# A change to a kernel

A Trainium2 kernel in Tile. Each change is traced through the code before it is run; then its result is given, and at the end why.

## The inputs

From the reference program:

~~~python
D_MODEL = 1024
BATCH = 1
SEQ = 256
DEPTH = 2
HEAD_DIM = 64
SB_HEADS = 8
MOBA_HEADS = 8
SB_WIDTH = SB_HEADS * HEAD_DIM
MOBA_WIDTH = MOBA_HEADS * HEAD_DIM
SB_Q_BLOCK = 128
MOBA_BLOCK = 256
MOBA_TOPK = 3
MOBA_Q_CHUNK = 128
ROPE_THETA = 500000.0
ROPE_DIM = HEAD_DIM // 4
D_FF = -(-8 * D_MODEL // (3 * 256)) * 256
DEEPNORM_ALPHA = (2 * DEPTH) ** 0.25
DEEPNORM_BETA = (8 * DEPTH) ** -0.25
LN_EPS = 1e-5
IN_COLS = 3 * SB_WIDTH + 3 * MOBA_WIDTH + 2 * D_MODEL
kernel_name = "hybrid_stickbreaking_moba_swiglu_deepnorm"
_drawn_inputs = setup_inputs
def setup_inputs(seed: int = 0) -> dict:
    key = jax.random.key(seed)
    ks = jax.random.split(key, 12)
    nrm = lambda k, shape, s: jax.random.normal(k, shape, jnp.float32) * s
    L = DEPTH
    return {
        "x": jax.random.normal(ks[0], (BATCH, SEQ, D_MODEL), jnp.float32),
        "w_in": nrm(ks[1], (L, D_MODEL, IN_COLS), D_MODEL ** -0.5),
        "w_branch_sb": nrm(ks[2], (L, SB_WIDTH, D_MODEL), SB_WIDTH ** -0.5),
        "w_branch_moba": nrm(ks[3], (L, MOBA_WIDTH, D_MODEL), MOBA_WIDTH ** -0.5),
        "w_out": nrm(ks[4], (L, D_MODEL, D_MODEL), D_MODEL ** -0.5 * DEEPNORM_BETA),
        "ln_mix_g": 1.0 + nrm(ks[5], (L, D_MODEL), 0.02),
        "ln_mix_b": nrm(ks[6], (L, D_MODEL), 0.02),
        "w_ffn_gate": nrm(ks[7], (L, D_MODEL, D_FF), D_MODEL ** -0.5),
        "w_ffn_up": nrm(ks[8], (L, D_MODEL, D_FF), D_MODEL ** -0.5),
        "w_ffn_down": nrm(ks[9], (L, D_FF, D_MODEL), D_FF ** -0.5 * DEEPNORM_BETA),
        "ln_ffn_g": 1.0 + nrm(ks[10], (L, D_MODEL), 0.02),
        "ln_ffn_b": nrm(ks[11], (L, D_MODEL), 0.02),
    }
def setup_inputs(seed=0):
    import zlib
    import numpy as np
    out = dict(_drawn_inputs(seed))
    spreads = {}
    factors = {}
    for name, (base, spread) in spreads.items():
        noise = np.random.default_rng([zlib.crc32(name.encode()), seed]).standard_normal(out[name].shape)
        drawn = base * np.exp(spread * noise) if base else spread * noise
        out[name] = __import__('jax').numpy.asarray(drawn.astype(out[name].dtype))
    for name, factor in factors.items():
        out[name] = (out[name] * factor).astype(out[name].dtype)
    return out
~~~

## The kernel

This version passes the check below. Parts that the changes do not touch are left out, as marked.

~~~python
from contextlib import ExitStack
import concourse.bass as bass
import concourse.tile as tile
from concourse import mybir
from concourse._compat import with_exitstack
F32 = mybir.dt.float32
F32R = mybir.dt.float32r
AF = mybir.ActivationFunctionType
OP = mybir.AluOpType
AX = mybir.AxisListType
PSUM = bass.MemoryType.PSUM
P = 128
DEPTH = 2
D = 1024
S = 256
KC = D // P
DH = 64
WIDTH = 512
NPAIR = 4
D_FF = 2816
NFC = D_FF // P
ROPE = 16
THETA = 500000.0
ALPHA = (2 * DEPTH) ** 0.25
EPS = 1e-5
# ... lines 26 to 31 stand in the diff
        self.t = self.act_t = self.dve_t = self.pool_t = 0.0
        self.sides = []
        self.busy = False
    def act(self, e, n, f, *args, **kw):
        f(*args, **kw)
        self.act_t = max(self.act_t, e) + n / 1200.0 + ACT_FIXED
        return self.act_t + HOP
    def dve(self, e, n, f, *args, **kw):
        f(*args, **kw)
        self.dve_t = max(self.dve_t, e) + n / 960.0 + DVE_FIXED
        return self.dve_t + HOP
    def pool(self, e, f, *args, **kw):
        f(*args, **kw)
        self.pool_t = max(self.pool_t, e) + 0.3
        return self.pool_t + HOP
    def add(self, gen, due=0.0, last=False):
        side = [gen, due]
        self.sides.insert(len(self.sides) if last or not self.sides else len(self.sides) - 1, side)
        return side
    def _step(self, side):
# ... lines 52 to 54 left out
        except StopIteration:
            self.sides.remove(side)
        self.busy = False
    def tick(self):
        if self.busy:
            return
        for side in list(self.sides):
            while side in self.sides and side[1] <= self.t:
                self._step(side)
    def start(self, gen):
        side = self.add(gen)
        if not self.busy:
            self._step(side)
        return side
    def finish(self, sides):
        left = [s for s in sides if s in self.sides]
        while left:
            side = min(left, key=lambda s: s[1])
            self._step(side)
            left = [s for s in left if s in self.sides]
class WeightStream:
# ... lines 76 to 85 stand in the diff
        return [slice(i * c, (i + 1) * c) for i in range(n)]
    def load(self, upto):
        while self.loaded < min(upto, self.total):
# ... lines 89 to 95 stand in the diff
            self.loaded += 1
    def line(self):
        nc, weave = self.nc, self.weave
# ... lines 99 to 105 stand in the diff
                yield weave.t + 0.2
                continue
# ... lines 108 to 115 stand in the diff
                e = weave.act(self.there[g], n, nc.scalar.copy, hi[:, sl], t[:, sl])
            if g - self.current > 0:
                yield e
            for sl in self._pieces(g):
                e = weave.dve(e, n, nc.vector.tensor_sub, lo[:, sl], t[:, sl], hi[:, sl].bitcast(F32))
# ... lines 121 to 135 stand in the diff
N_WARM = 7
LEAD = 2
BACKLOG = 0.37
HOP = 0.21
# ... lines 140 to 187 stand in the diff
    idle = unit("idle", [P, 512], F32R)
    nc.vector.memset(idle.bitcast(F32), 0.0)
    busy = bankC("busy", [P, 512])
    for i in range(N_WARM):
        nc.tensor.matmul(busy, idle[:, :P], idle, start=True, stop=True)
    def load_xT(t, ks):
        nc.sync.dma_start(xT_raw[t][:, ks, :], xT_in[:, t, ks, :])
    def split_xT(t, ks):
        n = (ks.stop - ks.start) * P
        hi = xT_hi[:, ks, t * P:(t + 1) * P]
        e = act(ws.dma_t, n, nc.scalar.copy, hi, xT_raw[t][:, ks, :])
        dve(e, n, nc.vector.tensor_sub, xT_lo[:, ks, t * P:(t + 1) * P], xT_raw[t][:, ks, :], hi.bitcast(F32))
    kcs = [slice(k, k + 2) for k in range(0, KC, 2)]
    ws.side = weave.add(ws.line(), last=True)
    load_xT(0, kcs[0])
    ws.load(1)
    load_xT(1, kcs[0])
    for i in range(1, 4):
        load_xT(0, kcs[i])
        ws.load(i + 1)
        load_xT(1, kcs[i])
    split_xT(0, kcs[0])
    ws.take(0)
    split_xT(1, kcs[0])
    for i in range(1, 4):
        split_xT(0, kcs[i])
        if i < 3:
            ws.take(i)
        split_xT(1, kcs[i])
    weave.t = 4.5
    def late_loads():
        nc.sync.dma_start(ident, ident_in)
        nc.sync.dma_start(rope, rope_in)
        nc.sync.dma_start(mask, mask_in)
        yield 60.0
        for t in range(2):
            nc.sync.dma_start(xs[t], x_in[t * P:(t + 1) * P, :])
    weave.add(late_loads(), 12.0)
    def mm(o, a, b, start, stop):
        nc.tensor.matmul(o, a, b, start=start, stop=stop)
        n = 1
        for d in b.shape[1:]:
            n *= d
        weave.t += max(n, 256) / 2400.0 + 0.002
    def mm3(o, s_hi, s_lo, m_hi, m_lo, start, stop):
        mm(o, s_hi, m_hi, start, False)
        mm(o, s_hi, m_lo, False, False)
        mm(o, s_lo, m_hi, False, stop)
        weave.tick()
    def transpose(o, a):
        nc.tensor.transpose(o, a, ident)
        weave.t += 0.11
    def pe_after(e):
        weave.t = max(weave.t, e)
    def pe_done():
        return weave.t + HOP
    def split_line(hi, lo, src, n, e):
        e = act(e, n, nc.scalar.copy, hi, src)
        yield e
        return dve(e, n, nc.vector.tensor_sub, lo, src, hi.bitcast(F32))
    def split_to(hi, lo, src, n):
        return weave.start(split_line(hi, lo, src, n, pe_done()))
    def tok_major(o, g, t, first, last, k0):
        hi, lo = ws.take(g)
        hi = hi.rearrange("p (k c) -> p k c", k=2)
        lo = lo.rearrange("p (k c) -> p k c", k=2)
        for k in range(2):
            ts = slice(t * P, (t + 1) * P)
            mm3(o, xT_hi[:, k0 + k, ts], xT_lo[:, k0 + k, ts], hi[:, k, :], lo[:, k, :],
                first and k == 0, last and k == 1)
    def both_tokens(name, g0, put):
        acc = [bankM(f"{name}{t}", [P, WIDTH]) for t in range(2)]
        order = ((0, 0), (1, 0), (0, 1), (1, 1), (0, 2), (0, 3)) if g0 == 0 else \
            ((0, 0), (0, 1), (0, 2), (1, 0), (1, 1), (0, 3))
# ... lines 262 to 268 stand in the diff
        hi, lo = ws.take(g)
        hi = hi.rearrange("p (k c) -> p k c", k=KC)
# ... lines 271 to 277 stand in the diff
        for c0, ps in o:
            cs = slice(c0, c0 + ps.shape[-1])
            mm3(ps, s_hi[:, ts], s_lo[:, ts], hi[:, cs], lo[:, cs], first, last)
    ROWS = [(slice(h * DH, (h + 1) * DH), slice((1 - h) * DH, (2 - h) * DH)) for h in range(2)]
    def stack_q(qs, src, n, c, e):
        for h, (a, b) in enumerate(ROWS):
# ... lines 284 to 305 stand in the diff
        a = small.tile([P, 8, ROPE], F32, tag="ra", name=f"{name}_ra{t}", bufs=1)
        b = small.tile([P, 8, ROPE], F32, tag="rb", name=f"{name}_rb{t}", bufs=1)
        cc = rope[:, t, 0, None, :].to_broadcast([P, 8, ROPE])
        s0 = rope[:, t, 1, None, :half].to_broadcast([P, 8, half])
        s1 = rope[:, t, 1, None, half:].to_broadcast([P, 8, half])
        mul = nc.vector.tensor_mul
        dve(e, P, mul, a, tmp[:, :, :ROPE], cc)
        dve(e, P // 2, mul, b[:, :, :half], tmp[:, :, half:ROPE], s0)
        dve(e, P // 2, mul, b[:, :, half:], tmp[:, :, :half], s1)
        e = dve(e, 2 * P, nc.vector.tensor_add, tmp[:, :, :ROPE], a, b)
        yield e + MARGIN
        tp = bankC(f"{name}_tp{t}", [P, NPAIR, P])
        flat = tmp.rearrange("p h d -> p (h d)")
        pe_after(e)
        for p in range(NPAIR):
# ... lines 321 to 424 stand in the diff
                   op0=OP.mult, op1=OP.add, accum_out=sum_out)
    def scale_shift(e, x, cols, sub, op, scale, g, b, e_scale):
        for c in cols:
            dve(e, c.stop - c.start, nc.vector.scalar_tensor_tensor, x[:, c], x[:, c], sub, g[:, c],
                op0=op, op1=OP.mult)
        for c in cols:
            e = dve(e_scale, c.stop - c.start, nc.vector.scalar_tensor_tensor, x[:, c], x[:, c], scale,
                    b[:, c], op0=OP.mult, op1=OP.add)
            yield c, e
    def norm_line(name, t, junk, gb):
        x = xs[t]
        st = small.tile([P, 2], F32, tag="st", name=f"{name}_st{t}")
        nmu = small.tile([P, 1], F32, tag="nmu", name=f"{name}_nmu{t}")
        ve = small.tile([P, 1], F32, tag="ve", name=f"{name}_ve{t}")
        e = pe_done()
        for h in range(2):
            e = residual(e, x, halves[h], junk[:, h, :], st[:, h:h + 1])
        e = dve(e, 16, nc.vector.tensor_scalar, nmu, st[:, 0:1], st[:, 1:2], -1.0 / D, op0=OP.add, op1=OP.mult)
        e2 = act(e, D + 100, nc.scalar.activation, junk, x.rearrange("p (h c) -> p h c", h=2), AF.Square,
                 bias=nmu, accum_out=ve)
        e2 = pool(e2, nc.gpsimd.tensor_scalar, ve, ve, 1.0 / D, EPS, op0=OP.mult, op1=OP.add)
        e2 = pool(e2, nc.gpsimd.tensor_tensor, ve, ve, mhalf, op=OP.pow)
        ends = [e for _, e in scale_shift(e, x, halves, nmu, OP.add, ve, *gb, e2)]
        for h in range(2):
            yield ends[h] + MARGIN
            tp = bankC(f"{name}_tp{t}{h}", [P, 4, P])
            pe_after(ends[h])
            for j in range(4):
                transpose(tp[:, j, :], x[:, (4 * h + j) * P:(4 * h + j + 1) * P])
            ks = slice(h * 4, (h + 1) * 4)
            ts = slice(t * P, (t + 1) * P)
            e = pe_done()
            yield e
            xT_ready[t] = yield from split_line(xT_hi[:, ks, ts], xT_lo[:, ks, ts], tp, 512, e)
    xT_ready = [0.0, 0.0]
    def last_norm(name, t, banks, gb, down):
        x = xs[t]
        st = small.tile([P, 3, 6], F32, tag="bn", name=f"{name}_bn{t}", bufs=1)
        mv = small.tile([P, 2], F32, tag="mv", name=f"{name}_mv{t}", bufs=1)
        ve = small.tile([P, 1], F32, tag="ve", name=f"{name}_ve{t}")
        cols = [slice(c0, c0 + ps.shape[-1]) for c0, ps in banks]
        if t == 0:
            down(banks)
        for i, (c0, ps) in enumerate(banks):
            if t == 1:
                down([(c0, ps)])
            residual(pe_done(), x, cols[i], ps)
            e = dve(0.0, cols[i].stop - c0, nc.vector.bn_stats, st[:, i, :], x[:, cols[i]])
        e = dve(e, 16, nc.vector.bn_aggr, mv, st[:, :len(banks), :])
        e2 = pool(e, nc.gpsimd.tensor_scalar, ve, mv[:, 1:2], EPS, None, op0=OP.add)
# ... lines 475 to 480 stand in the diff
            a = unit(f"ln{l}{i}{j}", [P, D])
            nc.sync.dma_start(a, ln_in[4 * l + 2 * i + j].partition_broadcast(P))
            tiles.append(a)
        return tiles
    norms = []
# ... lines 486 to 498 stand in the diff
            both_tokens(f"{L}pv", G, put_v)
            both_tokens(f"{L}pq", G + 4, put_q)
        else:
            for t in range(2):
                weave.finish(norms[:t + 1])
                pe_after(xT_ready[t])
                for j, put in enumerate((put_v, put_q)):
                    ps = bankM(f"{L}pvq{j}{t}", [P, WIDTH])
                    for i in range(4):
# ... lines 508 to 525 stand in the diff
            ps = bankM(f"{L}pg{c}", [P, 2, S])
# ... lines 527 to 553 stand in the diff
        for dst in waiting:
            act(0.0, 512, nc.scalar.activation, dst, dst, AF.Sigmoid)
        gb = load_gb(l, 0)
        m_t = [pair_tiles(f"{L}m{i}", [P, 4, S]) for i in range(2)]
        def m_parts(c):
            return m_t[c // 4][0][:, c % 4, :], m_t[c // 4][1][:, c % 4, :]
        for c in range(KC):
            g = G + 40 + c
            hi, lo = ws.take(g)
            hi = hi.rearrange("p (b k n) -> p b k n", b=2, k=4)
            lo = lo.rearrange("p (b k n) -> p b k n", b=2, k=4)
            ps = bankM(f"{L}pb{c}", [P, 2, S])
            for b, o in enumerate((o_sb, o_mb)):
# ... lines 567 to 590 stand in the diff
            e = dve(e, 256, nc.vector.tensor_mul, sg, sg, ps[:, 256:])
            yield e + MARGIN
            tp = bankC(name + "T", [P, 2, P])
            pe_after(e)
            for i in range(2):
                transpose(tp[:, i, :], sg[:, i * P:(i + 1) * P])
            ts = slice(t * P, (t + 1) * P)
            e = pe_done()
# ... lines 599 to 605 stand in the diff
            e = dve(e, S, nc.vector.tensor_mul, sg, sg, ps[:, 1, :])
            yield e
            yield from split_line(hi, lo, sg, S, e)
        sides = []
        for t in range(2):
            weave.finish(norms[:t + 1])
            pe_after(xT_ready[t])
            for j in range(2):
                ps = bankM(f"{L}pft{t}{j}", [P, 512])
                for i in range(4):
# ... lines 616 to 622 stand in the diff
            for b in range(2):
                feat_major(ps[:, b, :], G + 56 + 2 * c + b)
# ... lines 625 to 631 stand in the diff
                          (768, bankC(f"{L}pe2", [P, 512])[:, :256])])
        g = G + 100
# ... lines 634 to 647 stand in the diff
            else:
                last_norm(f"{L}b", t, banks[t], gb, down)
        weave.finish(norms[:1])
def _granules(a, l):
    import numpy as np
    def blk(wt, k0, nk, c0, n):
        return wt[k0 * P:(k0 + nk) * P, c0:c0 + n].reshape(nk, P, n).transpose(1, 0, 2)
    w_in, w_o = a["w_in"][l], a["w_out"][l]
    w_br = (a["w_branch_sb"][l], a["w_branch_moba"][l])
    w_g, w_u, w_d = a["w_ffn_gate"][l], a["w_ffn_up"][l], a["w_ffn_down"][l]
    gr = []
    for c0 in (1024, 1536):
        gr += [blk(w_in, 2 * i, 2, c0, 512) for i in range(4)]
    qk = [[blk(w_in, 0, KC, c0 + p * P, P) for c0 in (0, 512)] for p in range(NPAIR)]
    k_mb, v_mb = ([blk(w_in, 2 * i, 2, c0, 512) for i in range(4)] for c0 in (2048, 2560))
    gate = [[blk(w_in, 0, KC, c0 + c * P, P) for c0 in (3072, 4096)] for c in range(KC)]
    for part in (qk[0], k_mb, qk[1], v_mb, qk[2], gate[0], qk[3], *gate[1:]):
        gr += part
    for c in range(KC):
        gr.append(np.stack([blk(wb, 0, 4, c * P, P) for wb in w_br], axis=1))
    gr += [blk(w_o, c, 1, 0, D) for c in range(KC)]
# ... lines 669 to 671 left out
    for c in range(NTOK_FC, NFC):
        gr += [blk(m, 0, KC, c * P, P) for m in (w_g, w_u)]
    gr += [blk(w_d, c, 1, 0, D) for c in range(NFC)]
    assert len(gr) == NG_LAYER
    return [g.reshape(P, GCOLS) for g in gr]
def _constants():
# ... lines 678 to 681 left out
    sb = np.where(i[None, :] < i[:, None], f(0), f(NEG)).astype(f)
    mb = np.where(i[None, :] <= i[:, None], f(0), f(NEG)).astype(f)
    mask = np.stack([sb, mb], axis=1)
    inv_freq = f(THETA) ** (-np.arange(0, ROPE, 2, dtype=f) / f(ROPE))
    ang = np.arange(S, dtype=f)[:, None] * inv_freq[None, :]
# ... lines 687 to 689 left out
    return ident, mask, rope.astype(f)
_OUTS = [((1, S, D), "float32")]
def kernel(**inputs):
# ... lines 693 to 695 left out
    from concourse import mybir as _mybir
    from concourse.bass_utils import run_bass_kernel_spmd as _run
    a = {n: _np.asarray(v) for n, v in inputs.items()}
    x = a["x"].reshape(S, D)
    ident, mask, rope = _constants()
    named = {
        "w": _np.stack([g for l in range(DEPTH) for g in _granules(a, l)]),
        "xT": x.reshape(2, P, KC, P).transpose(3, 0, 2, 1),
        "x": x,
        "ln": _np.stack([a[n][l] for l in range(DEPTH)
                         for n in ("ln_mix_g", "ln_mix_b", "ln_ffn_g", "ln_ffn_b")]),
        "ident": ident, "mask": mask, "rope": rope,
# ... lines 708 to 710 left out
    for name, v in named.items():
        v = _np.ascontiguousarray(v)
        arrays[f"in_{name}_dram"] = v
        args.append(nc.dram_tensor(f"in_{name}_dram", v.shape, _mybir.dt.from_np(v.dtype), kind="ExternalInput").ap())
    outs = []
    for i, (shape, dtype) in enumerate(_OUTS):
        dt = _mybir.dt.from_np(_np.dtype(dtype))
        outs.append(nc.dram_tensor(f"out_{i}_dram", shape, dt, kind="ExternalOutput").ap())
# ... lines 719 to 722 left out
~~~

## The check

Each version is built for the chip and then run in the instruction-level simulator with its race detector on. The run must end, and the outputs must be finite and agree with the reference within bounds. A version can fail by a data race, a semaphore race, a deadlock, NaN or inf, wrong values, a read of memory that it has not written, or a refusal by the build. The simulator fills memory that was never written with NaN and refuses most reads of bytes that still belong to an earlier tile. Tile gives a tile its slot at its first write; tiles of one tag take their slots in the order in which the code first writes them, while other ready work may be reordered; a deadlock over slots is found when the kernel is built.

## Change 1, to the kernel above

~~~diff
--- before.py
+++ after.py
@@ -26,6 +26,8 @@
 NEG = -1e30
 GCOLS = 1024
 NG_LAYER = 122
+EARLY = [*range(8), 8, 14, 9, 15, *range(10, 14), 20, 24, 21, 25, *range(16, 20), 22, 23, *range(26, 40)]
+NACT = 13
 NTOK_FC = 4
 class Weave:
     def __init__(self):
@@ -76,10 +78,23 @@
     def __init__(self, nc, pool, w, total, weave):
         self.nc, self.pool, self.w, self.total, self.weave = nc, pool, w, total, weave
         self.loaded = self.split = 0
-        self.limit = NSPLIT - 1
+        self.done = -1
         self.current = 0
+        self.rings = [pool.tile([P, RING], F32R, name=n) for n in ("whi", "wlo")]
+        self._lay()
         self.dma_t = 1.7
         self.raw, self.parts, self.there, self.ready = {}, {}, {}, {}
+    def _lay(self):
+        self.place, self.after, there, c = [], [], [], 0
+        for g in range(self.total):
+            c += (shift(g % NG_LAYER) - c) % LINES
+            if c + GCOLS > RING:
+                c = shift(g % NG_LAYER)
+            hit = [m for m, b in there if b < c + GCOLS and c < b + GCOLS]
+            there = [(m, b) for m, b in there if m not in hit] + [(g, c)]
+            self.place.append(c)
+            self.after.append(max(hit, default=-1))
+            c += GCOLS
     def _pieces(self, g):
         n = 2 if g == 0 else 1
         c = GCOLS // n
@@ -89,7 +104,7 @@
             g = self.loaded
             t = self.pool.tile([P, GCOLS], F32, tag="raw", name=f"raw{g}", bufs=NRAW)
             for sl in self._pieces(g):
-                self.nc.sync.dma_start(t[:, sl], self.w[g, :, sl])
+                self.nc.sync.dma_start(t[:, sl], self.w[place(g), :, sl])
             self.raw[g] = t
             self.dma_t = max(self.dma_t, self.ready.get(g - NRAW, 0.0) + 0.5) + 1.46
             self.there[g] = self.dma_t + 1.0
@@ -99,7 +114,7 @@
         while self.split < self.total:
             g = self.split
             ahead = g - self.current
-            if g > self.limit:
+            if self.after[g] > self.done:
                 yield weave.t + 0.1
                 continue
             if ahead >= LEAD and max(weave.dve_t, weave.act_t) > weave.t + BACKLOG:
@@ -108,8 +123,7 @@
             self.load(g + NRAW)
             if ahead > 0:
                 yield self.there[g]
-            hi, lo = (self.pool.tile([P, GCOLS], F32R, tag=n, name=f"{n}{g}", bufs=NSPLIT)
-                      for n in ("whi", "wlo"))
+            hi, lo = (ring[:, self.place[g]:self.place[g] + GCOLS] for ring in self.rings)
             t = self.raw.pop(g)
             n = GCOLS // len(self._pieces(g))
             for sl in self._pieces(g):
@@ -121,15 +135,16 @@
             self.parts[g], self.ready[g] = (hi, lo), e
             self.split += 1
             self.load(g + 1 + NRAW)
-    def allow(self, g):
-        self.limit = max(self.limit, min(g, self.total - 1))
+    def used(self, g):
+        self.done = max(self.done, g)
     def take(self, g):
         self.current = max(self.current, g)
         while self.split <= g:
             self.weave._step(self.side)
         self.weave.t = max(self.weave.t, self.ready[g])
         return self.parts[g]
-HALF_LINE = 16
+LINES = 64
+RING = 10 * GCOLS + LINES
 NRAW = 4
 NSPLIT = 10
 HOLD = 8
@@ -140,48 +155,63 @@
 ACT_FIXED = 0.08
 DVE_FIXED = 0.06
 MARGIN = 0.29
-MB_GAP = 8.85
+MB_GAP = 16.0
+def place(g):
+    l, r = divmod(g, NG_LAYER)
+    return l * NG_LAYER + (EARLY[r] if r < len(EARLY) else r)
+def shift(r):
+    if 8 <= r < 12 or 16 <= r < 20 or 24 <= r < 40:
+        return 48
+    if 40 <= r < 48 or 64 <= r < 100:
+        return 16
+    return 0
 @with_exitstack
 def hybrid_trunk_kernel(ctx: ExitStack, tc: tile.TileContext, w, xT_in, x_in, ln_in,
                         ident_in, mask_in, rope_in, out):
     nc = tc.nc
+    big = ctx.enter_context(tc.tile_pool(name="big", bufs=1))
+    wpool = ctx.enter_context(tc.tile_pool(name="wpool", bufs=1))
+    acts = ctx.enter_context(tc.tile_pool(name="acts", bufs=NACT))
     const = ctx.enter_context(tc.tile_pool(name="const", bufs=1))
-    wpool = ctx.enter_context(tc.tile_pool(name="wpool", bufs=1))
-    acts = ctx.enter_context(tc.tile_pool(name="acts", bufs=11))
-    step = ctx.enter_context(tc.tile_pool(name="step", bufs=1))
-    acts2 = ctx.enter_context(tc.tile_pool(name="acts2", bufs=4))
-    step2 = ctx.enter_context(tc.tile_pool(name="step2", bufs=1))
-    work = ctx.enter_context(tc.tile_pool(name="work", bufs=3))
+    work = ctx.enter_context(tc.tile_pool(name="work", bufs=1))
     small = ctx.enter_context(tc.tile_pool(name="small", bufs=2))
     psM = ctx.enter_context(tc.tile_pool(name="psM", bufs=2, space=PSUM))
     psC = ctx.enter_context(tc.tile_pool(name="psC", bufs=2, space=PSUM))
-    psB = ctx.enter_context(tc.tile_pool(name="psB", bufs=2, space=PSUM))
+    psB = ctx.enter_context(tc.tile_pool(name="psB", bufs=1, space=PSUM))
     ctx.enter_context(tc.manual_schedule())
-    for pool_ in (step, step2):
-        nc.gpsimd.memset(pool_.tile([P, HALF_LINE], F32, name="fill"), 0.0)
-    def unit(name, shape, dt=F32, home=None):
-        return (home or acts).tile(shape, dt, tag="u4", name=name)
-    def pair_tiles(name, shape, home=None):
-        return tuple(unit(f"{name}_{n}", shape, F32R, home) for n in ("hi", "lo"))
+    def unit(name, shape, dt=F32):
+        return acts.tile(shape, dt, tag="u4", name=name)
+    def pair_tiles(name, shape):
+        return tuple(unit(f"{name}_{n}", shape, F32R) for n in ("hi", "lo"))
+    def small_work(name, shape):
+        return work.tile(shape, F32, tag="T", name=name, bufs=3)
+    def wide_work(name, dt=F32):
+        return work.tile([P, 4, 384], dt, tag="A", name=name, bufs=2)
     def bankM(name, shape):
         return psM.tile(shape, F32, tag="M", name=name)
     def bankC(name, shape):
         return psC.tile(shape, F32, tag="C", name=name)
-    def bankB(name, shape):
-        return psB.tile(shape, F32, tag="B", name=name)
+    def banksB(name):
+        return psB.tile([P, 4, 512], F32, tag="B", name=name)
     weave = Weave()
     ws = WeightStream(nc, wpool, w, DEPTH * NG_LAYER, weave)
     act, dve, pool = weave.act, weave.dve, weave.pool
     xT_raw = [unit(f"xT_raw{t}", [P, KC, P]) for t in range(2)]
+    big.tile([P, 32], F32, name="fill")
+    xT_hi = big.tile([P, KC, S], F32R, name="xT_hi")
+    xT_lo = big.tile([P, KC, S], F32R, name="xT_lo")
+    xs = [big.tile([P, D], F32, name=f"x{t}") for t in range(2)]
     ident = const.tile([P, P], F32, name="ident")
     rope = const.tile([P, 2, 2, ROPE], F32, name="rope")
-    xs = [const.tile([P, D], F32, name=f"x{t}") for t in range(2)]
-    xT_hi = const.tile([P, KC, S], F32R, name="xT_hi")
-    xT_lo = const.tile([P, KC, S], F32R, name="xT_lo")
+    sb_kl = const.tile([P, 2, 2, S], F32R, name="sb_kl")
+    ends = const.tile([P, 384], F32, name="ends")
     mask = const.tile([P, 2, P], F32, name="mask")
     zero = const.tile([P, 1], F32, name="zero")
     mhalf = const.tile([P, 1], F32, name="mhalf")
     warm = small.tile([P, 1], F32, tag="nmu", name="warm")
+    nc.gpsimd.memset(sb_kl.bitcast(F32), 0.0)
+    nc.gpsimd.memset(ends, 0.0)
+    nc.gpsimd.memset(ends[:, P - 1::2 * P], 1.0)
     nc.vector.memset(zero, 0.0)
     nc.vector.memset(mhalf, -0.5)
     nc.scalar.activation(warm, zero, AF.Sigmoid)
@@ -262,7 +292,7 @@
         for t, k in order + ((1, 2), (1, 3)):
             tok_major(acc[t], g0 + k, t, k == 0, k == 3, 2 * k)
             if t == 1:
-                ws.allow(g0 + k + NSPLIT)
+                ws.used(g0 + k)
             if k == 3:
                 put(t, acc[t])
     def feat_major(o, g):
@@ -271,7 +301,7 @@
         lo = lo.rearrange("p (k c) -> p k c", k=KC)
         for k in range(KC):
             mm3(o, hi[:, k, :], lo[:, k, :], xT_hi[:, k, :], xT_lo[:, k, :], k == 0, k == KC - 1)
-        ws.allow(g + NSPLIT)
+        ws.used(g)
     def token_out(o, g, t, s_hi, s_lo, first, last):
         hi, lo = ws.take(g)
         ts = slice(t * P, (t + 1) * P)
@@ -284,22 +314,20 @@
             e = act(e, n, nc.scalar.activation, qs[h][a], src[a], AF.Copy, scale=c)
         yield e
         for h, (a, b) in enumerate(ROWS):
-            dve(e, n, nc.vector.scalar_tensor_tensor, qs[h][b], src[a], c, qs[h][a].bitcast(F32),
-                op0=OP.mult, op1=OP.subtract)
+            e = dve(e, n, nc.vector.scalar_tensor_tensor, qs[h][b], src[a], c, qs[h][a].bitcast(F32),
+                    op0=OP.mult, op1=OP.subtract)
+        return e
     def twice_k(kh, kl, src, n, e):
         for h, (a, b) in enumerate(ROWS):
             e = act(e, n, nc.scalar.copy, kh[h][a], src[a])
         yield e
+        e2 = e
         for h, (a, b) in enumerate(ROWS):
-            e2 = dve(e, n, nc.vector.tensor_sub, kl[h][a], src[a], kh[h][a].bitcast(F32))
-            act(e, n, nc.scalar.copy, kh[h][b], kh[h][a].bitcast(F32))
-        yield e2
-        for h, (a, b) in enumerate(ROWS):
-            K_COPY(e2, n, kl[h][b], kl[h][a].bitcast(F32))
-    def K_COPY(e, n, o, i):
-        return act(e, n, nc.scalar.copy, o, i)
+            e2 = dve(e2, n, nc.vector.tensor_sub, kl[h][a], src[a], kh[h][a].bitcast(F32))
+            e = act(e, n, nc.scalar.copy, kh[h][b], kh[h][a].bitcast(F32))
+        return max(e, e2)
     def rope_line(name, ps, t, put):
-        tmp = work.tile([P, 8, DH], F32, tag="T", name=f"{name}_tok{t}")
+        tmp = small_work(f"{name}_tok{t}", [P, 8, DH])
         e = act(pe_done(), WIDTH, nc.scalar.copy, tmp, ps.rearrange("p (h d) -> p h d", d=DH))
         yield e
         half = ROPE // 2
@@ -321,104 +349,104 @@
             transpose(tp[:, p, :], flat[:, p * P:(p + 1) * P])
         yield pe_done()
         yield from put(tp, slice(t * P, (t + 1) * P), pe_done())
-    def scores(s, q, kh, kl, m):
+    HEADS = [(j, h) for j in range(2) for h in range(2)]
+    PARTS = ((0, P), (P, 384))
+    def scores(s, q, kh, kl, m, p0):
+        for i, (j, h) in enumerate(HEADS):
+            p = p0 + j
+            for c0, qs, ks in ((0, slice(0, P), slice(0, P)), (P, slice(P, S), slice(0, S))):
+                o = s[:, i, c0:c0 + ks.stop]
+                mm(o, q[h][:, p, qs], kh[h][:, p, ks], True, False)
+                mm(o, q[h][:, p, qs], kl[h][:, p, ks], False, True)
+        e = pe_done()
+        yield e
+        diag = s.rearrange("p h (a c) -> p h a c", c=256)[:, :, :, :P]
+        e = dve(e, 1024, nc.vector.tensor_add, diag, diag,
+                mask[:, m, None, None, :].to_broadcast([P, 4, 2, P]))
+        yield e
+        return e
+    def weighted(name, d, wt, v, oT, e):
+        yield e + MARGIN
+        pT = banksB(f"{name}_pT")
+        pe_after(e)
+        for i in range(4):
+            for c in range(3):
+                cs = slice(c * P, (c + 1) * P)
+                transpose(pT[:, i, cs], wt[:, i, cs])
+        e = pe_done()
+        yield e
+        for j in range(2):
+            parts = wide_work(f"{name}_p{j}", F32R)
+            parts = [parts[:, 2 * n:2 * n + 2] for n in range(2)]
+            e = yield from split_line(*parts, pT[:, 2 * j:2 * j + 2, :384], 768, e)
+            weave.start(product_line(f"{name}_o{j}", 2 * d + j, parts, v, oT, e))
+    def product_line(name, p, parts, v, oT, e):
+        yield e + MARGIN
+        pe_after(e)
+        o = bankC(name, [P, 2, S])
         for h in range(2):
-            for c0, qs, ks in ((0, slice(0, P), slice(0, P)), (P, slice(P, S), slice(0, S))):
-                o = s[:, h, c0:c0 + ks.stop]
-                mm(o, q[h][:, qs], kh[h][:, ks], True, False)
-                mm(o, q[h][:, qs], kl[h][:, ks], False, True)
+            va, vb = (x[:, 2 * p + h].rearrange("p a c -> p (a c)") for x in v)
+            for n, part in enumerate(parts):
+                mm(o[:, h, :], va, part[:, h, :S], h == n == 0, False)
+            for n, part in enumerate(parts):
+                mm(o[:, h, P:], vb, part[:, h, S:], False, h == n == 1)
         e = pe_done()
         yield e
-        diag = s.rearrange("p h (a c) -> p h a c", c=256)[:, :, :, :P]
-        e = dve(e, 512, nc.vector.tensor_add, diag, diag,
-                mask[:, m, None, None, :].to_broadcast([P, 2, 2, P]))
-        yield e
-        return e
-    def weighted(name, p, wt, v, oT, e):
+        low = small_work(f"{name}_low", [P, 2, S])
+        both = small_work(f"{name}_both", [P, S])
+        e = act(e, 2 * S, nc.scalar.copy, low[:DH], o[DH:])
+        yield e
+        for h, (a, b) in enumerate(ROWS):
+            e = dve(e, S, nc.vector.tensor_add, both[a], o[:DH, h, :], low[:DH, h, :])
+        yield e
+        yield from split_line(oT[0][:, p, :], oT[1][:, p, :], both, S, e)
+    def sb_line(name, d, q, q_there, ps, v, oT, done):
+        kh = work.tile([P, 2, 2, S], F32R, tag="sbkh", name=f"{name}kh")
+        kh, kl = ([x[:, h] for h in range(2)] for x in (kh, sb_kl))
+        e = yield from twice_k(kh, kl, ps, WIDTH, pe_done())
+        e = max(e, q_there[0])
         yield e + MARGIN
-        pT = bankB(f"{name}_pT", [P, 2, 512])
-        p_hi = work.tile([P, 2, 384], F32R, tag="ph", name=f"{name}_ph", bufs=1)
-        p_lo = work.tile([P, 2, 384], F32R, tag="pl", name=f"{name}_pl", bufs=1)
+        s = banksB(f"{name}_s")
         pe_after(e)
-        for h in range(2):
-            for i in range(3):
-                cs = slice(i * P, (i + 1) * P)
-                transpose(pT[:, h, cs], wt[:, h, cs])
-        e = pe_done()
-        yield e
-        e = yield from split_line(p_hi, p_lo, pT[:, :, :384], 768, e)
-        yield e + MARGIN
-        o = bankC(f"{name}_o", [P, 2, S])
-        vs = slice(p * P, (p + 1) * P)
-        pe_after(e)
-        for part, a, b, first, last in ((o, 0, slice(0, S), True, False),
-                                        (o[:, :, P:], 1, slice(S, 384), False, True)):
-            mm(part, v[0][:, a, vs], p_hi[:, :, b], first, False)
-            mm(part, v[1][:, a, vs], p_hi[:, :, b], False, False)
-            mm(part, v[0][:, a, vs], p_lo[:, :, b], False, last)
-        e = pe_done()
-        yield e
-        rows = [slice(h * DH, (h + 1) * DH) for h in range(2)]
-        for h, hs in enumerate(rows):
-            e = act(e, S, nc.scalar.copy, oT[0][hs, p, :], o[hs, h, :])
-        yield e
-        for h, hs in enumerate(rows):
-            dve(e, S, nc.vector.tensor_sub, oT[1][hs, p, :], o[hs, h, :], oT[0][hs, p, :].bitcast(F32))
-    BLOCKS = [(h, i, a, b) for h in range(2) for i, (a, b) in enumerate(((0, P), (P, 384)))]
-    def sb_line(name, p, ps, q, kh, kl, v, oT, done):
-        e = pe_done()
-        for h, (a, b) in enumerate(ROWS):
-            act(e, S, nc.scalar.activation, q[h][a], ps[a, 0, :], AF.Copy, scale=0.125)
-            e = act(e, S, nc.scalar.copy, kh[h][a], ps[a, 1, :])
-        yield e
-        for h, (a, b) in enumerate(ROWS):
-            dve(e, S, nc.vector.scalar_tensor_tensor, q[h][b], ps[a, 0, :], 0.125, q[h][a].bitcast(F32),
-                op0=OP.mult, op1=OP.subtract)
-            e2 = dve(e, S, nc.vector.tensor_sub, kl[h][a], ps[a, 1, :], kh[h][a].bitcast(F32))
-            act(e, S, nc.scalar.copy, kh[h][b], kh[h][a].bitcast(F32))
-        yield e2
-        for h, (a, b) in enumerate(ROWS):
-            e = K_COPY(e2, S, kl[h][b], kl[h][a].bitcast(F32))
-        yield e + MARGIN
-        s = bankB(f"{name}_s", [P, 2, 512])
-        pe_after(e)
-        e = yield from scores(s, q, kh, kl, 0)
-        keep = work.tile([P, 2, 384], F32, tag="T", name=f"{name}_keep")
-        beta = work.tile([P, 2, 384], F32, tag="T", name=f"{name}_beta")
-        e1 = act(e, 768, nc.scalar.activation, keep, s[:, :, :384], AF.Sigmoid, scale=-1.0)
-        e2 = act(e, 768, nc.scalar.activation, beta, s[:, :, :384], AF.Sigmoid)
+        e = yield from scores(s, q, kh, kl, 0, 0)
+        keep, beta = (wide_work(f"{name}_{n}") for n in ("keep", "beta"))
+        e1 = act(e, 1536, nc.scalar.activation, keep, s[:, :, :384], AF.Sigmoid, scale=-1.0)
+        e2 = act(e, 1536, nc.scalar.activation, beta, s[:, :, :384], AF.Sigmoid)
         done.append(name)
         yield e1
-        inc = work.tile([P, 2, 384], F32, tag="T", name=f"{name}_inc")
-        for h, i, a, b in BLOCKS:
-            dve(e1, b - a, nc.vector.tensor_tensor_scan, inc[:, h, a:b][:, ::-1], keep[:, h, a:b][:, ::-1],
-                zero.to_broadcast([P, b - a]), 1.0, OP.mult, OP.add)
-        e = dve(e2, 768, nc.vector.tensor_mul, beta[:, :, :383], beta[:, :, :383], inc[:, :, 1:])
-        yield from weighted(name, p, beta, v, oT, e)
-    def mb_line(name, p, q, kh, kl, v, oT, before, done):
-        while len(before) < NPAIR:
+        e1 = weave.pool(e1, nc.gpsimd.memset, keep[:, :, P - 1::2 * P], 0.0)
+        yield e1
+        w, nxt = (x.rearrange("p h c -> p (h c)") for x in (beta, keep))
+        for i in range(4):
+            back = keep[:, i, ::-1]
+            dve(e1, 2 * 384, nc.vector.tensor_tensor_scan, back, back, ends[:, ::-1], 1.0, OP.mult, OP.add)
+        e = dve(e2, 1536, nc.vector.tensor_mul, w[:, :1535], w[:, :1535], nxt[:, 1:])
+        yield from weighted(name, d, beta, v, oT, e)
+    def mb_line(name, d, q, kh, kl, v, oT, before, done):
+        while len(before) < 2:
             yield weave.t + 0.1
-        yield weave.t + MB_GAP * p
-        s = bankB(f"{name}_s", [P, 2, 512])
-        e = yield from scores(s, q, kh, kl, 1)
-        nmax = small.tile([P, 2, 2], F32, tag="nmax", name=f"{name}_nmax")
-        ssum = small.tile([P, 2, 2], F32, tag="ssum", name=f"{name}_ssum")
-        for i, (a, b) in enumerate(((0, P), (P, 384))):
-            e = dve(e, 2 * (b - a), nc.vector.tensor_reduce, nmax[:, :, i], s[:, :, a:b],
+        yield weave.t + MB_GAP * d
+        s = banksB(f"{name}_s")
+        e = yield from scores(s, q, kh, kl, 1, 2 * d)
+        nmax = small.tile([P, 4, 2], F32, tag="nmax", name=f"{name}_nmax")
+        ssum = small.tile([P, 4, 2], F32, tag="ssum", name=f"{name}_ssum")
+        for i, (a, b) in enumerate(PARTS):
+            e = dve(e, 4 * (b - a), nc.vector.tensor_reduce, nmax[:, :, i], s[:, :, a:b],
                     axis=AX.X, op=OP.max, negate=True)
         yield e
-        ex = work.tile([P, 2, 384], F32, tag="T", name=f"{name}_e")
-        for h, i, a, b in BLOCKS:
-            e = act(e, b - a + 200, nc.scalar.activation, ex[:, h, a:b], s[:, h, a:b], AF.Exp,
-                    bias=nmax[:, h, i:i + 1], accum_out=ssum[:, h, i:i + 1])
+        ex = wide_work(f"{name}_e")
+        for i in range(4):
+            for n, (a, b) in enumerate(PARTS):
+                e = act(e, b - a + 300, nc.scalar.activation, ex[:, i, a:b], s[:, i, a:b], AF.Exp,
+                        bias=nmax[:, i, n:n + 1], accum_out=ssum[:, i, n:n + 1])
         done.append(name)
         yield e
-        rec = small.tile([P, 2, 2], F32, tag="rec", name=f"{name}_rec")
-        dve(e, 32, nc.vector.reciprocal, rec, ssum)
-        for h, i, a, b in BLOCKS:
-            e = dve(e, b - a, nc.vector.tensor_scalar, ex[:, h, a:b], ex[:, h, a:b], rec[:, h, i:i + 1],
-                    None, op0=OP.mult)
-        yield from weighted(name, p, ex, v, oT, e)
+        rec = small.tile([P, 4, 2], F32, tag="rec", name=f"{name}_rec")
+        e = dve(e, 32, nc.vector.reciprocal, rec, ssum)
+        for n, (a, b) in enumerate(PARTS):
+            e = dve(e, 4 * (b - a), nc.vector.tensor_mul, ex[:, :, a:b], ex[:, :, a:b],
+                    rec[:, :, n:n + 1].to_broadcast([P, 4, b - a]))
+        yield from weighted(name, d, ex, v, oT, e)
     halves = [slice(h * 512, (h + 1) * 512) for h in range(2)]
     def residual(e, x, cs, ps, sum_out=None):
         return dve(e, cs.stop - cs.start, nc.vector.scalar_tensor_tensor, x[:, cs], x[:, cs], ALPHA, ps,
@@ -475,6 +503,10 @@
         e2 = pool(e2, nc.gpsimd.tensor_tensor, ve, ve, mhalf, op=OP.pow)
         for c, _ in scale_shift(e, x, cols, mv[:, 0:1], OP.subtract, ve, *gb, e2):
             nc.sync.dma_start(out[t * P:(t + 1) * P, c], x[:, c])
+    def v_parts(name):
+        return [unit(f"{name}{t}", [P, 2 * NPAIR, 2, DH], F32R) for t in range(2)]
+    def split_v(v, ps):
+        split_to(v[:, :, 0, :], v[:, :, 1, :], ps.rearrange("p (h c) -> p h c", c=DH), WIDTH)
     def load_gb(l, i):
         tiles = []
         for j in range(2):
@@ -486,13 +518,13 @@
     for l in range(DEPTH):
         G = l * NG_LAYER
         L = f"l{l}"
-        v_sb = pair_tiles(L + "vsb", [P, 2, WIDTH])
+        v_sb = v_parts(L + "vsb")
         q_mb = [unit(f"{L}qmb{h}", [P, NPAIR, S], F32R) for h in range(2)]
         def put_qmb(tp, ts, e):
             return stack_q([q[:, :, ts] for q in q_mb], tp, WIDTH, 0.125, e)
         ropes = []
         def put_v(t, ps):
-            split_to(v_sb[0][:, t, :], v_sb[1][:, t, :], ps, WIDTH)
+            split_v(v_sb[t], ps)
         def put_q(t, ps):
             ropes.append(weave.start(rope_line(L + "qmb", ps, t, put_qmb)))
         if l == 0:
@@ -508,18 +540,25 @@
                         g = G + 4 * j + i
                         tok_major(ps, g, t, i == 0, i == 3, 2 * i)
                         if t == 1:
-                            ws.allow(g + NSPLIT)
+                            ws.used(g)
                     put(t, ps)
-        o_sb = pair_tiles(L + "osb", [P, NPAIR, S], acts2)
-        sides, sigmoids, exps, gates, waiting = [], [], [], [], []
-        def sb_pair(p, g):
-            q, kh, kl = ([t[:, h, :] for h in range(2)] for t in
-                         (work.tile([P, 2, S], F32R, tag=f"sb{n}", name=f"{L}sb{n}{p}",
-                                    bufs=2 if n == "q" else 1) for n in ("q", "kh", "kl")))
-            ps = bankM(f"{L}pqk{p}", [P, 2, S])
-            feat_major(ps[:, 0, :], g)
-            feat_major(ps[:, 1, :], g + 1)
-            sides.append(weave.start(sb_line(f"{L}sb{p}", p, ps, q, kh, kl, v_sb, o_sb, sigmoids)))
+        sides, sigmoids, exps, gates, waiting, o_sb = [], [], [], [], [], []
+        def sb_pairs(d, g):
+            q = work.tile([P, 2, 2, S], F32R, tag="sbq", name=f"{L}sbq{d}")
+            q, there = [q[:, h] for h in range(2)], [0.0]
+            def q_line(ps):
+                there[0] = 1e9
+                there[0] = yield from stack_q(q, ps, WIDTH, 0.125, pe_done())
+            for n, name in enumerate("qk"):
+                ps = bankM(f"{L}p{name}{d}", [P, 2, S])
+                for j in range(2):
+                    feat_major(ps[:, j, :], g + 2 * n + j)
+                if n == 0:
+                    first = weave.start(q_line(ps))
+            weave.finish([first])
+            if not o_sb:
+                o_sb.extend(pair_tiles(L + "osb", [P, NPAIR, S]))
+            sides.append(weave.start(sb_line(f"{L}sb{d}", d, q, there, ps, v_sb, o_sb, sigmoids)))
         def gate(c, g):
             if c % 2 == 0:
                 gates.append(unit(f"{L}gate{c // 2}", [P, 2, 2, S]))
@@ -527,27 +566,26 @@
             for b in range(2):
                 feat_major(ps[:, b, :], g + b)
             dst = gates[c // 2][:, c % 2]
-            if len(exps) == NPAIR:
+            if len(exps) == 2:
                 act(pe_done(), 512, nc.scalar.activation, dst, ps, AF.Sigmoid)
             else:
                 act(pe_done(), 512, nc.scalar.copy, dst, ps)
                 waiting.append(dst)
-        sb_pair(0, G + 8)
+        sb_pairs(0, G + 8)
         k_mb = [[unit(f"{L}kmb{n}{h}", [P, NPAIR, S], F32R) for h in range(2)] for n in range(2)]
+        for h, (a, b) in enumerate(ROWS):
+            nc.gpsimd.memset(k_mb[1][h][b].bitcast(F32), 0.0)
         def put_kmb(tp, ts, e):
-            return twice_k(*([k[:, :, ts] for k in part] for part in k_mb), tp, WIDTH, e)
-        both_tokens(f"{L}pk", G + 10, lambda t, ps: ropes.append(weave.start(rope_line(L + "kmb", ps, t, put_kmb))))
-        sb_pair(1, G + 14)
-        v_mb = pair_tiles(L + "vmb", [P, 2, WIDTH])
-        both_tokens(f"{L}pu", G + 16, lambda t, ps: split_to(v_mb[0][:, t, :], v_mb[1][:, t, :], ps, WIDTH))
-        sb_pair(2, G + 20)
-        gate(0, G + 22)
-        sb_pair(3, G + 24)
+            yield from twice_k(*([k[:, :, ts] for k in part] for part in k_mb), tp, WIDTH, e)
+        both_tokens(f"{L}pk", G + 12, lambda t, ps: ropes.append(weave.start(rope_line(L + "kmb", ps, t, put_kmb))))
+        sb_pairs(1, G + 16)
+        v_mb = v_parts(L + "vmb")
+        both_tokens(f"{L}pu", G + 20, lambda t, ps: split_v(v_mb[t], ps))
+        gate(0, G + 24)
         weave.finish(ropes)
-        o_mb = pair_tiles(L + "omb", [P, NPAIR, S], acts2)
-        for p in range(NPAIR):
-            q, kh, kl = ([t[:, p, :] for t in part] for part in (q_mb, *k_mb))
-            sides.append(weave.add(mb_line(f"{L}mb{p}", p, q, kh, kl, v_mb, o_mb, sigmoids, exps)))
+        o_mb = pair_tiles(L + "omb", [P, NPAIR, S])
+        for d in range(2):
+            sides.append(weave.add(mb_line(f"{L}mb{d}", d, q_mb, *k_mb, v_mb, o_mb, sigmoids, exps)))
         for c in range(1, KC):
             gate(c, G + 24 + 2 * c)
         weave.finish(sides)
@@ -567,24 +605,25 @@
                 for k in range(4):
                     mm3(ps[:, b, :], hi[:, b, k, :], lo[:, b, k, :],
                         o[0][:, k, :], o[1][:, k, :], k == 0, k == 3)
-            ws.allow(g + NSPLIT)
-            mt = work.tile([P, 2, S], F32, tag="T", name=f"{L}mt{c}")
+            ws.used(g)
+            mt = small_work(f"{L}mt{c}", [P, 2, S])
             dve(pe_done(), 512, nc.vector.tensor_mul, mt, gates[c // 2][:, c % 2], ps)
             e = dve(0.0, S, nc.vector.tensor_add, mt[:, 0, :], mt[:, 0, :], mt[:, 1, :])
             weave.add(split_line(*m_parts(c), mt[:, 0, :], S, e), e)
         norms = []
+        accs = banksB(f"{L}pw")
         for t in range(2):
-            acc = bankB(f"{L}pw{t}", [P, 2, 512])
+            acc = accs[:, 2 * t:2 * t + 2]
             for c in range(KC):
                 token_out([(512 * h, acc[:, h, :]) for h in range(2)], G + 48 + c, t, *m_parts(c), c == 0, c == KC - 1)
                 if t == 1:
-                    ws.allow(G + 48 + NSPLIT + c)
+                    ws.used(G + 48 + c)
             norms.append(weave.start(norm_line(f"{L}a", t, acc, gb)))
-        h_t = [pair_tiles(f"{L}h{i}", [P, 4, S], acts2 if i < 2 else None) for i in range((NFC + 3) // 4)]
+        h_t = [pair_tiles(f"{L}h{i}", [P, 4, S]) for i in range((NFC + 3) // 4)]
         def h_parts(c):
             return h_t[c // 4][0][:, c % 4, :], h_t[c // 4][1][:, c % 4, :]
         def h_line(name, ps, j, t):
-            sg = work.tile([P, 256], F32, tag="T", name=name)
+            sg = small_work(name, [P, 256])
             e = act(pe_done(), 256, nc.scalar.activation, sg, ps[:, :256], AF.Sigmoid)
             yield e
             dve(e, 256, nc.vector.tensor_mul, sg, sg, ps[:, :256])
@@ -599,7 +638,7 @@
             yield e
             yield from split_line(h_t[0][0][:, 2 * j:2 * j + 2, ts], h_t[0][1][:, 2 * j:2 * j + 2, ts], tp, 256, e)
         def swiglu_line(name, ps, hi, lo):
-            sg = work.tile([P, S], F32, tag="T", name=name)
+            sg = small_work(name, [P, S])
             e = act(pe_done(), S, nc.scalar.activation, sg, ps[:, 0, :], AF.Sigmoid)
             yield e
             dve(e, S, nc.vector.tensor_mul, sg, sg, ps[:, 0, :])
@@ -616,7 +655,7 @@
                     g = G + 56 + 4 * j + i
                     tok_major(ps, g, t, i == 0, i == 3, 2 * i)
                     if t == 1:
-                        ws.allow(g + NSPLIT)
+                        ws.used(g)
                 sides.append(weave.start(h_line(f"{L}sg{t}{j}", ps, j, t)))
         for c in range(NTOK_FC, NFC):
             ps = bankM(f"{L}pf{c}", [P, 2, S])
@@ -625,7 +664,8 @@
             weave.start(swiglu_line(f"{L}sf{c}", ps, *h_parts(c)))
         weave.finish(sides)
         gb = load_gb(l, 1)
-        acc = [bankB(f"{L}pd{t}", [P, 2, 512]) for t in range(2 if l < DEPTH - 1 else 1)]
+        accs = banksB(f"{L}pd")
+        acc = [accs[:, 2 * t:2 * t + 2] for t in range(2 if l < DEPTH - 1 else 1)]
         banks = [[(512 * h, a[:, h, :]) for h in range(2)] for a in acc]
         if l == DEPTH - 1:
             banks.append([(0, bankM(f"{L}pe0", [P, 512])), (512, bankM(f"{L}pe1", [P, 512])[:, :256]),
@@ -634,14 +674,14 @@
         for c in range(NFC - HOLD):
             for t in range(2):
                 token_out(banks[t], g + c, t, *h_parts(c), c == 0, False)
-            ws.allow(g + NSPLIT + c)
+            ws.used(g + c)
         norms = []
         for t in range(2):
             def down(part, t=t):
                 for c in range(NFC - HOLD, NFC):
                     token_out(part, g + c, t, *h_parts(c), False, c == NFC - 1)
                     if t == 1:
-                        ws.allow(g + NSPLIT + c)
+                        ws.used(g + c)
             if l < DEPTH - 1:
                 down(banks[t])
                 norms.append(weave.start(norm_line(f"{L}b", t, acc[t], gb)))
~~~

### Trace

1. Hunks in order.
- `EARLY`, `NACT`, `place`, `shift`: granule order in layer positions 0 to 39, and column offsets.
- `WeightStream`: tags whi/wlo with 10 slots become two tiles of `RING` = 10304 columns, gated by `after`/`done`; `allow` becomes `used`.
- Pools: `acts2`, `step` and `step2` go; acts has 13 slots, T three, A two; psB is one slot of four banks.
- New constants `sb_kl` and `ends`, with memsets.
- `stack_q`, `twice_k`: low K is zero in the second half.
- `scores`, `weighted`, `sb_line`, `mb_line`: four heads at a time; `product_line`: two.
- V tiles become [P, 8, 2, 64]; `sb_pairs` replaces `sb_pair`; `accs` holds both token accumulators.

2. Granule order. `EARLY` has 8+4+4+4+4+2+14 = 40 entries. Positions 8 to 11 read 8, 14, 9, 15, which are q0, q1, k0, k1. `sb_pairs` consumes `g + 2 * n + j`, so q takes 8, 9 and k takes 10, 11. Positions 12 to 15 are k_mb (10 to 13), 16 to 19 are q2, q3, k2, k3, 20 to 23 are v_mb, 24 and 25 are gate 0. Calls use G+12, G+16, G+20, G+24. All match.

3. Ring: can `take` spin because `after[g] > done`? Hand run: g0 to g7 at 0 to 7168, g8 at 8240, g9 at 9264 (end 10288), g10 wraps to 48 and hits g0, g1, so after is 1. g12 is at 2112 (after 3), g18 at 8304 (after 9), g19 wraps (after 10). g37 at 9264 hits nothing listed, although g27 ended at 9328; g36 already demanded g27, and splits are sequential, so the bytes are covered. g40 at 2128 has after 31, g47 wraps to 16 (after 38), g55 at 8256 has after 46, g56 ends exactly at 10304. g100 at 3136 has after 91. In layer 1, g146 wraps to 48 over g137 and g162 at 6224 has after 153. The distance is never below 9. The longest hold is eight granules (token outputs, G to G+7 in layer 1, `HOLD = 8`), needing at least 8. No spin. The physical reuse is a tracked overlap inside one tile.

4. SBUF, per partition. Rings 82432, raw 16384, big 128+16384+8192 = 24704, acts 53248, work 6144+12288+4096+4096 = 26624. Const: 512+256+4096+1536+1024 = 7424 plus two small. With 32-byte rounding these two add 64, and small is about 1024+96+32+384 = 1536. Sum 212416 against about 212,800, about 400 bytes spare. With 128-byte rounding it would be 213888, over by about 1,100. The removed `HALF_LINE = 16` tile of 64 bytes was there to shift addresses by half a line, which has meaning only under a rounding below 128. The fit is tight but points to the smaller rounding. `fill` is never written and never read.

5. PSUM. psM 2 + psC 2 + psB 4 banks = 8. In `scores` each head has its own bank; the second `start=True` in a bank comes after the first block is finished, and the Trainium skill's PSUM page says it clears bits, not data. In `product_line` `h == n == 0` starts once; the h=1 columns find clear bits and overwrite, then accumulate. That is the idiom of `first_mm` only on the first matmul of the bank.

6. Split math. `qs` rows a hold q_hi and rows b q_lo. `kh` holds k_hi in both; `kl` rows b are zero by the memsets of `sb_kl` and `k_mb[1][h][b]`, never overwritten since `twice_k` writes only `kl[h][a]`. The result is three of four products; only lo times lo is lost.

7. Scan. `keep[:, :, P - 1::2 * P]` zeroes columns 127 and 383, and `ends` is 1 there. Reversed: column 383 gives 0*1+1 = 1, then products, and at 127 the state resets to 1. These last keys are masked, so their keep was 1 and beta 0. Weight c uses `nxt` c+1; columns 127, 383 and each head's crossing multiply a zero beta by a finite value; element 1535 stays a zero beta. Correct, and in-place elements go in the same direction.

8. V product. `va` is 64 hi and 64 lo columns, so output rows 0:64 are hi, 64:128 lo. `low[:DH]` copies the lo rows, and the add has one PSUM input. `part[:, h, :S]` and `S:` match the transposed blocks.

9. acts slots. gates[0] written: v_sb 2, q 2, k 4, o_sb 2, v_mb 2, gate 1 = 13. gates[1] needs v_sb back, whose readers are the sb products about 20 us after `sb_pairs(1)`; gates[1] is written about 25 us after. gates[2] then makes 13, and o_mb needs q and k back, free at mb1's scores (16 us), before mb0's product (about 22). FFN: h_t 12 + gb 2 = 14. gb's second DMA blocks the sync queue until h_t[0] is released by granules G+100 to G+103. `self.load(g + 1 + NRAW)` after splitting G+99 already issued through G+103, so the release comes.

10. A slots and psB. Can `p1` of sb1 wait for `p0`'s products behind mb0's transposes? mb0 reaches its transposes only after reduce and eight exps, some 10 us after its scores; sb1's `p0` product is emitted about 2 us after its own transposes. Not on this schedule.

11. `weave.start(product_line(...))` is not in `sides`, so `weave.finish(sides)` does not wait for the last one. Is `o_mb` read at k=3 before it is written? Gates 1 to 7 take 7*5.2 = 36.5 us of PE plus about 9 us of attention work, 46 us. mb1 starts at 16 and needs about 21 us unloaded, perhaps 27 loaded, ending near 43. The read comes 2.3 us after the gates. The margin is thin, but the estimate puts the write first, since `tick` runs after each `mm3`. The body of `_step` is left out, so exact times cannot be formed.

12. Weighing. No certain fault was found. Riskiest is the `o_mb` read of step 11, closed only by the gate loop's length through `weave.tick()` in `mm3`; next the about 400 bytes of step 4, then slot timing. The forecast is a pass.

Verdict before the run: it passes the check (chance of passing: 75 in 100).

### Result

The version deadlocked.

~~~text
DeadlockException: Deadlock detected!
Tile l0sb1_pT_971 (needed by I-972, InstMatmult from kernel.py::268) is waiting for a slot of tag 'B' of pool 'psB' (bufs=1); all of that tag's slots are held by l0mb0_s_947.
Tile raw33_1099 (needed by I-1100, InstDMACopy from kernel.py::107) is waiting for a slot of tag 'raw' of pool 'wpool' (bufs=4); all of that tag's slots are held by raw29_844, raw30_848, raw31_877, raw32_966.
If the tiles on a line above must be live at the same time, raise bufs= for their tag or give some of them another tag.
  line 759, in kernel: with _tile.TileContext(nc) as tc:
~~~

## Trying a fix

The message says `l0sb1_pT` wants psB's only slot, held by `l0mb0_s`. The change made `bufs=1`, but `mb_line` starts once both `sigmoids` exist, before sb1 has transposed. mb0's scores take the slot; sb1's transposes are emitted before mb0's exps, its last readers. PE stalls, and the ACT work ahead of those exps likely waits for PE; `raw33` waits for splits of raw29 to raw32. Lines must take turns through `pT` and its products, which also frees both A slots. Delay exposes acts: gates[1] needs `v_sb`; q 2, k 4, o_sb 2, v_mb 2 and three gates fill 13, so gates[3] and `o_mb` need mb1's scores. These waits, and the unfinished products of step 11, are made explicit.

~~~diff
--- before.py
+++ after.py
@@ -75,4 +75,8 @@
             self._step(side)
             left = [s for s in left if s in self.sides]
+    def until(self, ready):
+        while not ready():
+            self.t = max(self.t, min(s[1] for s in self.sides))
+            self.tick()
 class WeightStream:
     def __init__(self, nc, pool, w, total, weave):
@@ -359,4 +363,5 @@
                 mm(o, q[h][:, p, qs], kh[h][:, p, ks], True, False)
                 mm(o, q[h][:, p, qs], kl[h][:, p, ks], False, True)
+        scored.append(p0)
         e = pe_done()
         yield e
@@ -380,5 +385,8 @@
             parts = [parts[:, 2 * n:2 * n + 2] for n in range(2)]
             e = yield from split_line(*parts, pT[:, 2 * j:2 * j + 2, :384], 768, e)
-            weave.start(product_line(f"{name}_o{j}", 2 * d + j, parts, v, oT, e))
+            sides.append(weave.start(product_line(f"{name}_o{j}", 2 * d + j, parts, v, oT, e)))
+        while len(outs) < 2 * len(scored):
+            yield weave.t + 0.1
+        turn.clear()
     def product_line(name, p, parts, v, oT, e):
         yield e + MARGIN
@@ -391,4 +399,5 @@
             for n, part in enumerate(parts):
                 mm(o[:, h, P:], vb, part[:, h, S:], False, h == n == 1)
+        outs.append(name)
         e = pe_done()
         yield e
@@ -400,4 +409,6 @@
             e = dve(e, S, nc.vector.tensor_add, both[a], o[:DH, h, :], low[:DH, h, :])
         yield e
+        while oT is not o_sb and len(scored) < 4:
+            yield weave.t + 0.1
         yield from split_line(oT[0][:, p, :], oT[1][:, p, :], both, S, e)
     def sb_line(name, d, q, q_there, ps, v, oT, done):
@@ -407,4 +418,7 @@
         e = max(e, q_there[0])
         yield e + MARGIN
+        while turn:
+            yield weave.t + 0.1
+        turn.append(name)
         s = banksB(f"{name}_s")
         pe_after(e)
@@ -427,4 +441,7 @@
             yield weave.t + 0.1
         yield weave.t + MB_GAP * d
+        while turn:
+            yield weave.t + 0.1
+        turn.append(name)
         s = banksB(f"{name}_s")
         e = yield from scores(s, q, kh, kl, 1, 2 * d)
@@ -544,4 +561,5 @@
                     put(t, ps)
         sides, sigmoids, exps, gates, waiting, o_sb = [], [], [], [], [], []
+        scored, outs, turn = [], [], []
         def sb_pairs(d, g):
             q = work.tile([P, 2, 2, S], F32R, tag="sbq", name=f"{L}sbq{d}")
@@ -562,4 +580,8 @@
         def gate(c, g):
             if c % 2 == 0:
+                if c == 2:
+                    weave.until(lambda: len(outs) >= 4)
+                if c == 6:
+                    weave.until(lambda: len(scored) == 4)
                 gates.append(unit(f"{L}gate{c // 2}", [P, 2, 2, S]))
             ps = bankM(f"{L}pg{c}", [P, 2, S])
@@ -589,5 +611,5 @@
         for c in range(1, KC):
             gate(c, G + 24 + 2 * c)
-        weave.finish(sides)
+        weave.until(lambda: not any(s in weave.sides for s in sides))
         for dst in waiting:
             act(0.0, 512, nc.scalar.activation, dst, dst, AF.Sigmoid)
~~~

Each line now holds psB from its scores until both product matmuls are emitted, so no B or A tile is requested ahead of its predecessor's readers. gates[1], gates[3] and `o_mb` wait for the emissions that free their acts slots, and all products precede the branch reads. `until` advances the clock, so pollers cannot pin it. No space is added. Remaining risks are T or C slots in unseen timing, the estimate of about 400 bytes spare, and faults after this point. A pass is likelier than not. Chance of passing: 72 in 100.

The patched version passed the check.

The run confirms that the patched order builds and computes correctly in the simulator; it was not run on a chip. The patch cures the deadlock but orders more than psB needs: `turn` lasts until both products' matmuls are written, giving up overlap between lines. The waits in `gate`, the `o_mb` wait and the final `until` were not tested alone. The ACT link marked likely stays unproven, and `until` rests on the left-out body of `_step`.

## Why change 1 failed

With one slot, a tile's last reader must not be queued behind work that waits for the next tile of that tag. This comes from the message and the first-write rule: time estimates in `Weave` choose the written order, and nothing in them checks that order against the slots. Before the change psB had two slots, so one foreign scores tile could stand between a line's `_s` and `_pT` without leaving the transposes short.

On a chip. The build stops while the instructions are being ordered, so no program exists and nothing reaches a chip.

The trace in hindsight. Step 10 went wrong. It asked whether "`p1` of sb1" could wait behind mb0's transposes, and never whether mb0's scores tile could fall between sb1's `_s` and `_pT`. It put mb0's transposes "some 10 us after its scores" and used that to close the question. Most of that time is the reduces and exps that keep the slot held, while sb1 has only a short memset, four scans and a multiply, about 5 us by the model's costs, between its sigmoids and its `pT`. The lines `bufs=1`, `done.append(name)` before `yield e1`, and `MB_GAP * d` with d = 0 showed it.

Step 5 counted psB as four banks that fit, but did not list its claimants in written order. Step 9 likewise closed slot order on time estimates; the patched version replaces some of them with explicit waits, though no run shows that the estimates would have failed.

Step 11's thin point, that `product_line` is outside `sides`, is closed in the patched version. Whether it would have failed is not shown. Recounting the ring offsets of step 3 and the sum of 212416 in step 4 gives the same numbers.

To carry over. When interleaved generators share a tag, write out the order of first writes across all of them. Then check, for each tile that must wait for a slot, that the last use of the tile holding it is not queued behind work that needs the waiting tile, on its own engine or through another engine's queue.
